# A change to a kernel

A Trainium2 kernel in raw Bass. Each change is traced through the code before it is run; then its result is given, and at the end why.

## The inputs

From the reference program:

~~~python
D_MODEL = 2048
BATCH = 1
SEQ = 512
DEPTH = 1
MEM_LEN = 256
EPS = 1e-6
HG_HEADS = 6
HG_DK = 128
HG_DV = 128
HG_WIDTH = HG_HEADS * HG_DK
HG_CHUNK = 64
DIL_GROUPS = ((128, 1), (512, 4), (2048, 16))
DIL_HEADS_PER_GROUP = 4
DIL_HEADS = DIL_HEADS_PER_GROUP * len(DIL_GROUPS)
DIL_HEAD_DIM = 64
DIL_WIDTH = DIL_HEADS * DIL_HEAD_DIM
DIL_QBLOCK = 128
ALIBI_MAX = 8.0
MEM_HEADS = 4
MEM_HEAD_DIM = 128
MEM_WIDTH = MEM_HEADS * MEM_HEAD_DIM
N_BRANCH = 3
MIX_WIDTH = HG_WIDTH + DIL_WIDTH + MEM_WIDTH
N_IN = 5 * HG_WIDTH + 3 * DIL_WIDTH + MEM_WIDTH + N_BRANCH * D_MODEL
PEER_HEADS = 8
PEER_NKEYS = 128
PEER_N_EXPERTS = PEER_NKEYS * PEER_NKEYS
PEER_HALF = 128
PEER_QDIM = 2 * PEER_HALF
PEER_TOPK = 16
PEER_TBLOCK = 64
kernel_name = "hybrid_hgrn2_dilated_mem_peer_encoder"
_drawn_inputs = setup_inputs
def setup_inputs(seed: int = 0) -> dict:
    key = jax.random.key(seed)
    ks = jax.random.split(key, 20)
    f32 = jnp.float32
    def nrm(k, shape, scale):
        return jax.random.normal(k, shape, f32) * scale
    D = D_MODEL
    return {
        "x": nrm(ks[0], (BATCH, SEQ, D), 1.0),
        "mem": nrm(ks[1], (BATCH, MEM_LEN, D), 1.0),
        "g_mix": 1.0 + nrm(ks[2], (DEPTH, D), 0.02),
        "w_in": nrm(ks[3], (DEPTH, D, N_IN), D ** -0.5),
        "b_gate": nrm(ks[4], (DEPTH, N_BRANCH * D), 0.02),
        "lb_fwd_logits": nrm(ks[5], (DEPTH + 1, HG_WIDTH), 0.1),
        "lb_bwd_logits": nrm(ks[6], (DEPTH + 1, HG_WIDTH), 0.1),
        "g_hgrn": 1.0 + nrm(ks[7], (DEPTH, HG_DV), 0.02),
        "w_mem_kv": nrm(ks[8], (DEPTH, D, 2 * MEM_WIDTH), D ** -0.5),
        "g_mem": 1.0 + nrm(ks[9], (DEPTH, D), 0.02),
        "w_up": nrm(ks[10], (DEPTH, MIX_WIDTH, D), MIX_WIDTH ** -0.5),
        "w_out": nrm(ks[11], (DEPTH, D, D), D ** -0.5),
        "g_ffn": 1.0 + nrm(ks[12], (DEPTH, D), 0.02),
        "w_peer_q": nrm(ks[13], (DEPTH, D, PEER_HEADS * PEER_QDIM), D ** -0.5),
        "peer_sub_keys": nrm(ks[14], (DEPTH, 2, PEER_NKEYS, PEER_HALF), PEER_HALF ** -0.5),
        "peer_u": nrm(ks[15], (DEPTH, PEER_N_EXPERTS, D), D ** -0.5),
        "peer_v": nrm(ks[16], (DEPTH, PEER_N_EXPERTS, D), 0.5),
        "g_final": 1.0 + nrm(ks[17], (D,), 0.02),
    }
def setup_inputs(seed=0):
    import zlib
    import numpy as np
    out = dict(_drawn_inputs(seed))
    spreads = {}
    factors = {'b_gate': 5.08, 'g_hgrn': 14.327, 'g_mem': 7.655, 'g_final': 7.988, 'g_ffn': 3.147}
    for name, (base, spread) in spreads.items():
        noise = np.random.default_rng([zlib.crc32(name.encode()), seed]).standard_normal(out[name].shape)
        drawn = base * np.exp(spread * noise) if base else spread * noise
        out[name] = __import__('jax').numpy.asarray(drawn.astype(out[name].dtype))
    for name, factor in factors.items():
        out[name] = (out[name] * factor).astype(out[name].dtype)
    return out
~~~

## The kernel

This version passes the check below. Parts that the changes do not touch are left out, as marked.

~~~python
from contextlib import ExitStack
import concourse.bass as bass
from concourse import mybir
ALU = mybir.AluOpType
ACT = mybir.ActivationFunctionType
F32 = mybir.dt.float32
F32R = mybir.dt.float32r
U32 = mybir.dt.uint32
I32 = mybir.dt.int32
AX_X = mybir.AxisListType.X
P = 128
D = 2048
KT = D // P
T = 512
# ... lines 15 to 24 left out
NK = 128
LEVELS = [64, 32, 16, 8, 4, 2, 1]
HT = 8
HW = HT * P
DMW = T + 3 * P
# ... lines 30 to 51 left out
TD = T - P
# ... lines 53 to 60 left out
TG = TD // P
NE = NK * NK
HID_BLOCK = 16
ROW_BUFS = 3
ROW_LAG = 4
# ... lines 66 to 72 stand in the diff
DILATIONS = (1, 4, 16)
REACH = 64
C_ID, C_ONE, C_DM = 0, P, 2 * P
C_SCAN = C_DM + 3 * DMW
C_IOTA = C_SCAN + TT * (P + 1)
C_IO16 = C_IOTA + P
C_SL = C_IO16 + TOPK
NCONST = C_SL + 12
# ... lines 81 to 86 left out
class Steps:
    def __init__(self, sem, names, base=0):
        self.sem, self.names, self.n = sem, list(names), len(names)
        self.where = {s: k + 1 for k, s in enumerate(self.names)}
        self.base, self.next = base, 0
        assert len(self.where) == self.n
    def done(self, instruction, name):
        assert self.names[self.next % self.n] == name, (self.names[self.next % self.n], name)
        self.next += 1
        instruction.then_inc(self.sem, 1)
    def at(self, name, it=0):
        return it * self.n + (self.base + self.where[name])
    def wait(self, eng, name, it=0):
        eng.wait_ge(self.sem, self.at(name, it))
    def wait_iterations(self, eng, it):
        eng.wait_ge(self.sem, it * self.n + self.base)
def norm_names(r):
    act = ["sqrt"] + [f"hi{k}" for k in range(KT)]
    xn, lo = [f"xn{k}" for k in range(KT)], [f"lo{k}" for k in range(KT)]
# ... lines 106 to 142 left out
def gathers_at():
    at = {}
# ... lines 145 to 158 left out
TRIPLES = [(tt, a) for tt in range(TT) for a in range(2)]
# ... lines 160 to 193 left out
def topk_names():
# ... lines 195 to 200 left out
    return dve + ["sub", "hi", "lo", "hif", "lof", "eq0", "pr0", "out0", "eq1", "pr1", "out1"]
def encoder_block_kernel(nc, x_t, mem_t, const, level_mask, params, sub_keys_t,
                         w_kv, w_in, w_up, w_out, w_pq, w_u, w_v, out_t):
    ctx = ExitStack()
    with ctx:
        def sb(name, shape, dt=F32):
            return ctx.enter_context(nc.sbuf_tensor(name, shape, dt))
        def sem(name):
            return ctx.enter_context(nc.semaphore(name))
# ... lines 210 to 214 left out
        act_dram = dram("gelu_scratch", [NK, P, T])
        gates_dram = dram("gate_matrix_scratch", [NK, P, TD])
        v_rows = dram("expert_rows_scratch", [NE, D])
        extra_dram = dram("extra_tokens_scratch", [3, EXTRA, P])
# ... lines 219 to 226 stand in the diff
            return early_a[:, k] if k < 2 else early_b[:, k - 2]
        cst = sb("constants", [P, NCONST])
        lmask = sb("level_masks", [P, 7, P], I32)
        prm = sb("parameters", [P, NPRM])
        lbt = sb("lower_bounds", [P, HG, 4])
        small = sb("small", [P, 160])
        WA = 15400
        arena = sb("arena", [P, WA])
        arena_at = nc.sbuf_base - 4 * WA
        ident = cst[:, C_ID:C_ID + P]
        ones = cst[:, C_ONE:C_ONE + P]
        dist = cst[:, C_DM:C_DM + 3 * DMW].rearrange("p (g w) -> p g w", g=3)
        scan_ones = cst[:, C_SCAN:C_SCAN + TT * (P + 1)]
        iota = cst[:, C_IOTA:C_IOTA + P]
        iota16 = cst[:, C_IO16:C_IO16 + TOPK]
        psum = ctx.enter_context(nc.psum_tensor("banks", [P, 8, T], F32))
        bank = [psum[:, b] for b in range(8)]
# ... lines 244 to 248 left out
        half_done = sem("half_done")
# ... lines 250 to 280 left out
        gates_added = [sem(f"gates_added{t}") for t in range(TG)]
        gelu_out = [sem(f"gelu_out{b}") for b in range(2)]
# ... lines 283 to 305 left out
        t_hi = sem("quarter_sum_hi")
        t_lo = sem("quarter_sum_lo")
        pair_sum = sem("pair_weight_sum")
# ... lines 309 to 315 stand in the diff
        summed = [sem(f"squares_summed{r}") for r in range(4)]
        norm_constants = sem("norm_constants")
        means = sem("means_of_squares")
        norm = [tuple(Steps(sem(f"norm_{e}{r}"), n) for e, n in zip(("act", "dve"), norm_names(r)))
                for r in range(4)]
        odd_low = {r: Steps(sem(f"norm_pool{r}"), [f"lo{k}" for k in range(1, KT, 2)]) for r in (0, 2)}
# ... lines 322 to 345 left out
        def carve(at, *shape):
            n = 1
            for k in shape:
                n *= k
            assert at + n <= WA, (at, shape)
            v = arena[:, at:at + n]
            names = "abcd"[:len(shape)]
            if len(shape) > 1:
                v = v.rearrange(f"p ({' '.join(names)}) -> p {' '.join(names)}",
                                **{k: s for k, s in zip(names[:-1], shape[:-1])})
            return v
# ... lines 357 to 427 left out
        sel = a(3, TT, P)
# ... lines 429 to 431 left out
        tab = cst[:, C_DM:C_DM + 3 * DMW]
# ... lines 433 to 442 left out
        skt = tab[:, 1024:1024 + 2 * NK].rearrange("p (a b) -> p a b", a=2)
        eg = qpt
        y = carve(0, KT, T)
# ... lines 446 to 463 stand in the diff
        rows = a(ROW_BUFS, D)
        gsb = early_b[:].rearrange("p a b -> p (a b)").rearrange("p (r j t) -> p r j t", r=2, j=4)
        agb = tab[:, 0:4 * TD].rearrange("p (a b) -> p a b", a=4)
# ... lines 467 to 470 left out
        gate_index = tab[:, 4 * TD + 5 * P:4 * TD + (5 + TG) * P].bitcast(U32).rearrange("p (a b) -> p a b", a=TG)
        per_extra = tab[:, 4 * TD + (5 + TG) * P:4 * TD + (5 + TG) * P + 4 * E_SLOTS]\
# ... lines 473 to 478 left out
        extra_sums = [early_a[:].rearrange("p a b -> p (a b)"), eg.rearrange("p a b -> p (a b)")]
        extra_turns = [bank[VALUE_BANK[2 + h]][:, TD:T].rearrange("p (k t) -> p k t", t=EXTRA) for h in range(TURNS)]
        gate_place = sw.rearrange("p a b c -> p (a b c)")[:, 0:TG * P].rearrange("p (a b) -> p a b", a=TG)
# ... lines 482 to 510 left out
        def _(sp):
            def stream(w, first):
                skip = 4 if first == 0 else 0
                for s in range(skip):
                    sp.dma_start(raw[s][:], w[s]).then_inc(w_loaded[s], 16)
                with sp.Fori(skip // 4, w.shape[0] // 4) as i:
                    for s in range(4):
                        sp.wait_ge(w_lo_made, 4 * i + (first + s - 3))
                        sp.dma_start(raw[s][:], w[4 * i + s]).then_inc(w_loaded[s], 16)
            zeros = early_b[:].rearrange("p a b -> p (a b)").rearrange("p (j t) -> p j t", j=HT)
            row_pieces = v_rows.rearrange("(jb jl i) (kt d) -> jb kt i jl d", jl=HT, i=P, d=P)
            def stream_and_move(w, first, pieces):
                for n in range(w.shape[0]):
                    s = n % 4
                    sp.wait_ge(w_lo_made, first + n - 3)
                    sp.dma_start(raw[s][:], w[n]).then_inc(w_loaded[s], 16)
                    if w is w_in and n in range(24, 40):
                        sp.wait_ge(zeros_made, 1)
                        sp.dma_start(gates_dram[HT * (n - 24):HT * (n - 23)].rearrange("j p t -> p j t"), zeros)\
                            .then_inc(gates_zeroed, 16)
                    if n < len(pieces):
                        q = pieces[n]
                        if q >= 4:
                            sp.wait_ge(v_moved[q % 4], 16 * (q // 4))
                        sp.dma_start(row_pieces[q // KT, q % KT], w_v[q]).then_inc(v_moved[q % 4], 16)
            def load_pair(i):
                def load(name, half):
                    sp.dma_start(raw[raw_of[name]][:], w_u[4 * i + (2 * PAIRS_FROM + half)])\
                        .then_inc(w_loaded[raw_of[name]], 16)
                if isinstance(i, int) and i == 0:
                    for s, name in enumerate(("11", "12", "21", "22")):
                        sp.wait_ge(w_lo_made, 2 * (C_U + PAIRS_FROM) + s - 3)
                        load(name, s)
                else:
                    sp.wait_ge(pair_sum, 4 * i + 3)
                    load("11", 0)
# ... lines 547 to 553 stand in the diff
                    sp.dma_start(raw[s][:], w[s]).then_inc(w_loaded[s], 16)
                def gates(r):
                    sp.dma_start(gsb[:, r, :, 0:TV], gates_dram[4 * r:4 * r + 4][:, :, 0:TV].rearrange("j p t -> p j t"))\
                        .then_inc(gates_read[r], 16)
                def residual(part):
                    two = slice(2 * part, 2 * part + 2)
                    sp.dma_start(yv[:, two], res_dram[two].rearrange("k p t -> p k t")).then_inc(residual_in[part], 16)
                sp.wait_ge(pair_sum, 4 * PAIRS + 3)
                load(0)
# ... lines 563 to 577 stand in the diff
                        sp.wait_ge(value_low, by_dve + 1)
                    else:
                        sp.wait_ge(w_lo_made, by_pool + (first + 1))
                for n in range(4, KT):
                    low_made(0, n - 4)
                    sp.dma_start(raw[n % 4][:], w[n]).then_inc(w_loaded[n % 4], 16)
                    for part in {4: (0,), 5: (1,), 6: (2, 3), 7: (4,), 8: (5,), 9: (6,), 10: (7,)}.get(n, ()):
                        residual(part)
                with sp.Fori(1, w.shape[0] // KT) as s:
                    for x in range(KT):
                        if x < 4:
                            sp.wait_ge(w_lo_made, (KT - DVE_LOWS) * s + (first + x - len(FIRST_DVE_LOWS)))
                        else:
                            low_made(s, x - 4)
                        sp.dma_start(raw[x % 4][:], w[KT * s + x]).then_inc(w_loaded[x % 4], 16)
# ... lines 593 to 608 left out
        def _(pool):
            def low_halves(first, end):
                with pool.Fori(first // 4, end // 4) as i:
                    for s in range(4):
                        pool.wait_ge(w_hi_made, 4 * i + (s + 1))
                        nc.gpsimd.tensor_tensor(wlo[s][:], raw[s][:], whi[s][:], ALU.subtract).then_inc(w_lo_made, 1)
            def odd_tiles(r, src, his, lows):
                for k in range(1, KT, 2):
                    norm[r][0].wait(pool, f"hi{k}")
# ... lines 618 to 625 left out
            def add_gate(tt, e):
                if tt == 0 and e == 0:
                    pool.wait_ge(sparse_index, N_INDEX)
                    pool.wait_ge(gates_zeroed, 16 * NK // HT)
# ... lines 630 to 639 left out
            pool.dma_start(extra_dram[2], sel[last_tokens, 2, TG - 1]).then_inc(extra_out, 16)
# ... lines 641 to 645 left out
            def gather_extra_act(j):
                if j == 0:
                    pool.wait_ge(extra_in, 16)
                    for b in range(2):
                        pool.wait_ge(gelu_out[b], 16 * (NK // 2) + 16)
# ... lines 651 to 678 left out
        def _(act):
            A = nc.scalar
            def round_half(q, s, first=False):
# ... lines 682 to 684 left out
                A.activation(whi[s][:], raw[s][:], ACT.Copy).then_inc(w_hi_made, 1)
            def ahead(n, i, per, part):
                m = 2 * n + 4 + part
# ... lines 688 to 690 left out
            for b in range(2):
                act.dma_start(src_mem[:, HT * b:HT * b + HT], mem_t[:, HT * b:HT * b + HT]).then_inc(mem_in[b], 16)
            act.dma_start(cst[:, 0:C_DM], const[:, 0:C_DM]).then_inc(consts_in, 16)
            act.dma_start(prm[:], params).then_inc(consts_in, 16)
            for b in range(2):
                act.dma_start(src_x[:, HT * b:HT * b + HT], x_t[:, HT * b:HT * b + HT]).then_inc(x_in[b], 16)
            act.dma_start(cst[:, C_DM:NCONST], const[:, C_DM:NCONST]).then_inc(masks_in, 16)
            act.dma_start(lmask[:], level_mask).then_inc(masks_in, 16)
            act.sem_inc(acc_free, 2)
            act.sem_inc(acc2_free, 2)
            for s_ in (*gate_out, dil_out, hg_out, *gelu_out):
                act.sem_inc(s_, 16)
# ... lines 703 to 709 stand in the diff
                    act.wait_ge(summed[r], k - n + 1)
                A.activation(square_slot(r, k, width), src[:, k], ACT.Square).then_inc(squared[r], 1)
            def norm_root(r, width):
                act.wait_ge(means, 2 * r + 1)
# ... lines 714 to 719 left out
            def norm_hi(r, src, k, out):
                norm[r][1].wait(act, f"xn{k}")
                norm[r][0].done(A.activation(out, src, ACT.Copy), f"hi{k}")
            for k in range(KT):
                if k % HT == 0:
                    round_half(0, k // HT, first=True)
                    act.wait_ge(mem_in[k // HT], 16)
# ... lines 727 to 737 left out
            norm[0][1].wait(act, f"lo{KT - 2}")
            odd_low[0].wait(act, f"lo{KT - 1}")
            for c in range(N_KV):
# ... lines 741 to 744 left out
                A.activation(kvm[:, c], acc[c % 2][:, 0:MEM], ACT.Copy).then_inc(acc_free, 1)
                ahead(c, 0, 2, 1)
                if c < 3:
                    for k in range((0, 6, 11)[c], (6, 11, KT)[c]):
                        if k % HT == 0:
                            act.wait_ge(x_in[k // HT], 16)
# ... lines 751 to 754 left out
            norm[1][1].wait(act, f"lo{KT - 1}")
            with act.Fori(0, N_MQ // 2) as i:
                for u in range(2):
                    ahead(C_MQ + u, i, 2, 0)
                    chunk_ready(C_MQ + u, i, 2)
                    A.activation(qm[:, 2 * i + u], acc[u][:], ACT.Copy).then_inc(acc_free, 1)
                    ahead(C_MQ + u, i, 2, 1)
            def gate_chunk_out(n, i, per, b, waited):
                act.wait_ge(gate_out[b], waited + 16)
                A.activation(gst[:, b], acc[n % 2][:], ACT.Copy).then_inc(acc_free, 1)
# ... lines 765 to 788 left out
            for i in range(DIL_S):
                first = C_D + i * N_D
                def exponentials(q):
# ... lines 792 to 794 left out
                    for g in range(3):
                        lo, hi = (P * v for v in key_tiles(g, TRIPLES[q][0]))
# ... lines 797 to 832 left out
            act.wait_ge(gates_zeroed, 16 * NK // HT)
            act.dma_start(early_a[:], mix_dram[0:2].rearrange("k p t -> p k t")).then_inc(mix_in[0], 16)
            act.dma_start(early_b[:], mix_dram[2:HT].rearrange("k p t -> p k t")).then_inc(mix_in[0], 16)
            def hg_head(p, v, last=False):
# ... lines 837 to 839 left out
                for c in range(N_HGC - 1):
# ... lines 841 to 844 left out
                    if c == 0:
                        hd.wait_iterations(act, i)
                        A.activation(hq, a_[:], ACT.Copy).then_inc(acc_free, 1)
                    elif c == 1:
                        A.activation(hv, a_[:], ACT.Copy).then_inc(acc_free, 1)
# ... lines 850 to 912 left out
            def mix_high(k):
                if k in (0, HT):
                    act.wait_ge(mix_in[k // HT], 32 if k == 0 else 16)
                if k == KT - 1:
                    hd.wait(act, "o2", HG - 1)
                A.activation(xhi[:, k], mix_tile(k), ACT.Copy).then_inc(mix_hi, 1)
# ... lines 919 to 948 left out
            for k in range(KT):
# ... lines 950 to 952 left out
                A.activation(xhi[:, k], merged[:, k], ACT.Copy).then_inc(merged_hi, 1)
# ... lines 954 to 975 left out
            norm[2][1].wait(act, f"lo{KT - 2}")
            odd_low[2].wait(act, f"lo{KT - 1}")
# ... lines 978 to 981 left out
            def query_chunk(u, i):
                chunk_ready(C_PQ + u, i, 2)
                A.activation(qpt[:, u], acc[u][:], ACT.Copy).then_inc(acc2_free, 1)
# ... lines 985 to 997 left out
            def expert_chunk(c, i, per, beside=None, after=None, staging=eg):
# ... lines 999 to 1006 left out
                act.wait_ge(gelu_out[u], i * (8 * per) + 16 * (c // 2) + 16)
                A.activation(staging[:, u], acc[n % 2][:], ACT.Gelu).then_inc(acc2_free, 1)
                ahead(n, i, per, 1)
                act.wait_ge(acc2_free, i * per + (2 * PH + c + 3))
                act.dma_start(act_dram[i * per + c], staging[:, u]).then_inc(gelu_out[u], 16)
# ... lines 1012 to 1019 left out
            A.activation(sel[:, 2], sel[:, 2], ACT.Exp).then_inc(gate_exp, 1)
            expert_chunks(U_1, U_2)
            def operand_hi(i, u, name):
                n = operand_number(i, u, name)
                if name in raw_of:
                    act.wait_ge(w_loaded[raw_of[name]], 64 * i + 16 * (pair_load + u) + 16)
                else:
                    act.wait_ge(pair_sum, 16 * i + (4 * (u + 1) + int(name[1])))
                if isinstance(n, int) and n <= 4:
                    act.wait_ge(half_done, 2 * (C_U + PAIRS_FROM) + n - 4)
                else:
                    act.wait_ge(pair_done, n - 4)
                A.activation(whi[operand_slot(u, name)][:], operand_source(name), ACT.Copy).then_inc(pair_hi, 1)
            def last_chunk_ahead(c, names, beside=None):
                operand_hi(0, 0, names[0])
                if beside is not None:
                    beside()
                chunk_ready(C_U + c, 0, 2)
                act.wait_ge(gelu_out[c % 2], 16 * (c // 2) + 16)
                A.activation(eg[:, c % 2], acc[c % 2][:], ACT.Gelu).then_inc(acc2_free, 1)
                operand_hi(0, 0, names[1])
                act.wait_ge(acc2_free, 2 * PH + c + 3)
                act.dma_start(act_dram[c], eg[:, c % 2]).then_inc(gelu_out[c % 2], 16)
# ... lines 1043 to 1056 stand in the diff
            def load_gelu(s, k):
                act.dma_start(agb[:, k % 4, 0:TV], act_dram[8 * s + k, :, 0:TV]).then_inc(gelu_in[k % 4], 16)
            def hidden(s, k, half):
                act.wait_ge(hid_product, 8 * s + (k + 1))
                A.activation(xhi[:, 8 * half + k, 0:TV], product_at(s, k), ACT.Copy).then_inc(hid_hi, 1)
            def gelu_after_product(k):
                act.wait_ge(hid_product, k + 1)
                load_gelu((k + 4) // 8, (k + 4) % 8)
                if k % 4 == 3:
                    load_gates(1, k // 4)
            def value_hi(s):
                act.wait_ge(w_loaded[s], 16 * (2 * C_V // 4) + 16)
# ... lines 1069 to 1117 stand in the diff
            for k in range(4):
                load_gelu(0, k)
            for u in range(4):
                pair(PAIRS // 4 - 1, u, u == 3)
            for b in range(2):
                act.wait_ge(gelu_out[b], 16 * (NK // 2) + 16)
            def sub_block(s, par, prepare, more):
                for x in range(KT):
                    if prepare and x in prepared_at(s):
                        k = prepared_at(s).index(x)
                        hidden(s + 1, k, 1 - par)
# ... lines 1129 to 1135 left out
                    if isinstance(s, int) and s == 15:
                        if x == 0:
                            act.wait_ge(rows_added, E_SLOTS + P)
                            for c in range(4):
                                A.activation(saved[:, T * c:T * c + T], bank[4 + c], ACT.Copy).then_inc(sparse_saved, 1)
# ... lines 1141 to 1162 left out
        @block.vector
        def _(dve):
            V = nc.vector
            for s_ in (dd.sem, hd.sem, tk.sem):
# ... lines 1167 to 1173 stand in the diff
            V.memset(epsilon, EPS).then_inc(norm_constants, 1)
            def sum_tile(r, k, width):
                dve.wait_ge(squared[r], k + 1)
                if k == 0:
# ... lines 1178 to 1203 left out
            def norm_rest(r, src, width, gcol, his=None, lows=None):
# ... lines 1205 to 1210 left out
                def lo(k):
                    na_.wait(dve, f"hi{k}")
# ... lines 1213 to 1238 left out
            V.memset(early_b[:], 0.0).then_inc(zeros_made, 1)
# ... lines 1240 to 1308 left out
            for i in range(DIL_S):
# ... lines 1310 to 1317 left out
                def maxima(q):
                    tt, a_ = TRIPLES[q]
                    u = q % 2
                    for g in range(3):
                        lo, hi = (P * v for v in key_tiles(g, tt))
# ... lines 1323 to 1334 left out
                def weights(q):
# ... lines 1336 to 1345 left out
                    for g in range(3):
                        lo, hi = (P * v for v in key_tiles(g, TRIPLES[q][0]))
# ... lines 1348 to 1378 left out
            def hg_head(pair, v, last=False):
                i = 2 * pair + v
                hd.done(V.tensor_copy(hpar, lbt[:, i]), "par")
                for d in range(2):
                    dve.wait_ge(acc_free, pair * (2 * N_H) + (C_H + N_H * v + 2 + d + 3))
# ... lines 1384 to 1480 left out
            def mix_low(k):
                dve.wait_ge(mix_hi, k + 1)
                V.tensor_tensor(xlo[:, k], mix_tile(k), xhi[:, k], ALU.subtract).then_inc(mix_lo, 1)
# ... lines 1484 to 1492 left out
            def merged_low(k):
                dve.wait_ge(merged_hi, k + 1)
                V.tensor_tensor(xlo[:, k], merged[:, k], xhi[:, k], ALU.subtract).then_inc(merged_lo, 1)
            def merge_tile(u, i, last=False):
                j = 2 * i + u
                between = merged_low if last else (lambda k: None)
# ... lines 1499 to 1542 left out
            with dve.Fori(0, PH) as i:
# ... lines 1544 to 1584 left out
                tk.done(V.tensor_scalar(phi, pos, 4, None, ALU.logical_shift_right), "hi")
                tk.done(V.tensor_scalar(plo, pos, 15, None, ALU.bitwise_and), "lo")
                tk.wait(dve, "lo", i)
# ... lines 1588 to 1601 left out
            V.reduce_sum(bsum, e, AX_X).then_inc(gate_soft, 1)
# ... lines 1603 to 1605 left out
            V.tensor_tensor(e, e, brcp.unsqueeze(2).broadcast_to([P, TT * PH, TOPK]), ALU.mult).then_inc(gate_soft, 1)
# ... lines 1607 to 1637 left out
            (h11, h12, h21, h22), (l11, l12, l21, l22) = ([quarter(v, a_, b) for a_ in range(2) for b in range(2)]
                                                          for v in (xhi, xlo))
            other = summed_t["t4"][0]
            quarter_step(V.tensor_tensor(other, l22, l12, ALU.subtract))
            for k, part in enumerate(t3_parts):
                four = slice(4 * k, 4 * k + 4)
                quarter_step(V.tensor_tensor(part, h22[:, four], h12[:, four], ALU.subtract))
                quarter_step(V.tensor_tensor(part, part, other[:, four], ALU.add))
            t1, t2, t4 = (summed_t[n][1] for n in ("t1", "t2", "t4"))
            quarter_step(V.tensor_tensor(other, l12, l11, ALU.subtract))
            quarter_step(V.tensor_tensor(t1, h12, h11, ALU.subtract))
            quarter_step(V.tensor_tensor(t1, t1, other, ALU.add))
            assert step[0] == T_READY[0]
            quarter_step(V.tensor_tensor(t2, h22, t1, ALU.subtract))
            quarter_step(V.tensor_tensor(t2, t2, l22, ALU.add))
            assert step[0] == T_READY[1]
            quarter_step(V.tensor_tensor(t4, h21, t2, ALU.subtract))
            quarter_step(V.tensor_tensor(t4, t4, l21, ALU.add))
# ... lines 1656 to 1662 stand in the diff
                    V.tensor_tensor(xlo[:, 4 * k:4 * k + 4, TH:T], t3_parts[k], xhi[:, 4 * k:4 * k + 4, TH:T],
                                    ALU.subtract).then_inc(t_lo, 1)
            def weights_in(i, u, *names):
                for n in names:
                    dve.wait_ge(w_loaded[raw_of[n]], 64 * i + 16 * (pair_load + u) + 16)
            def weight_sum(i, u, k):
                a11, a12, a21, a22 = (raw[s][:] for s in range(4))
                if k == 1:
                    weights_in(i, u, "21", "22")
                    ins = V.tensor_tensor(sums["s1"], a21, a22, ALU.add)
                if k == 2:
                    weights_in(i, u, "11")
                    dve.wait_ge(pair_sum, 16 * i + (4 * (u + 1) + 1))
                    ins = V.tensor_tensor(sums["s2"], sums["s1"], a11, ALU.subtract)
                if k == 3:
                    ins = V.tensor_tensor(sums["s3"], a11, a21, ALU.subtract)
                if k == 4:
                    weights_in(i, u, "12")
                    ins = V.tensor_tensor(sums["s4"], a12, sums["s2"], ALU.subtract)
                ins.then_inc(pair_sum, 1)
            def operand_lo(i, u, name):
                dve.wait_ge(pair_hi, operand_number(i, u, name))
                s = operand_slot(u, name)
                V.tensor_tensor(wlo[s][:], operand_source(name), whi[s][:], ALU.subtract).then_inc(pair_lo, 1)
            weight_sum(0, 0, 1)
# ... lines 1688 to 1739 stand in the diff
                dve.wait_ge(gates_read[k // 4], 16 * s + 16)
                dve.wait_ge(gelu_in[k % 4], 32 * s + 16 * (k // 4 + 1))
                if not isinstance(s, int) or s > 0:
                    dve.wait_ge(hid_lo, 8 * s + k)
                elif k >= 4:
                    dve.wait_ge(hid_lo, (2, 3, 4, 5)[k - 4])
                V.tensor_tensor(product_at(s, k), agb[:, k % 4, 0:TV], gsb[:, k // 4, k % 4, 0:TV], ALU.mult)\
                    .then_inc(hid_product, 1)
            def low_part(s, k, half):
# ... lines 1749 to 1766 stand in the diff
                if e < 0 and n % E_BLOCK == 0:
                    block = slice(n, n + E_BLOCK)
                    dve.wait_ge(extra_act_in[n // E_BLOCK], 16 * E_BLOCK)
# ... lines 1770 to 1790 left out
            def value_low_half(n):
                m = 2 * C_V + n
                dve.wait_ge(w_hi_made, m + 1)
                V.tensor_tensor(wlo[m % 4][:], raw[m % 4][:], whi[m % 4][:], ALU.subtract).then_inc(value_low, 1)
# ... lines 1795 to 1826 left out
        def _(pe):
            M = nc.tensor
# ... lines 1829 to 1857 left out
            def mean_of_squares(r, width, sums):
                last = square_slot(r, KT - 1, width)
# ... lines 1860 to 1875 left out
            def tiles_split(r):
                return lambda k: (odd_low[r] if r in odd_low and k % 2 else norm[r][1]).wait(pe, f"lo{k}")
# ... lines 1878 to 1922 left out
            for k, (h, tt) in enumerate(units):
# ... lines 1924 to 1929 left out
                md.wait(pe, f"sp{h}{tt}")
# ... lines 1931 to 1940 left out
            for i in range(DIL_S):
                first = C_D + i * N_D
                def scores_of(q):
                    tt, a_ = TRIPLES[q]
                    r = slice(64 * a_, 64 * a_ + 64)
                    for g in range(3):
                        lo, hi = (P * v for v in key_tiles(g, tt))
# ... lines 1948 to 1972 left out
                for q, (tt, a_) in enumerate(TRIPLES):
# ... lines 1974 to 1978 left out
                    for g in range(3):
                        dd.wait(pe, f"sp{q}{g}", i)
                        if q:
                            (da if g else dd).wait(pe, f"ev{q - 1}{2 if g else 0}", i)
                        lo, hi = key_tiles(g, tt)
# ... lines 1984 to 1993 left out
                    if a_:
                        if tt >= 2:
                            dd.wait(pe, f"od{tt - 2}", i)
                        for g in range(3):
                            lo, hi = key_tiles(g, tt)
# ... lines 1999 to 2006 left out
            def hg_head(p, v):
# ... lines 2008 to 2019 left out
                for x in range(2 * N_HG_GATES + 2):
# ... lines 2021 to 2052 left out
                    if x == 12:
                        hd.wait(pe, "sb0", i)
                        for tt in range(TT):
                            o = bank[6][:, P * tt:P * tt + P]
                            cols = slice(P * tt, P * tt + P)
# ... lines 2058 to 2125 left out
                chunk_half(C_U, 0, 2, x)
                if x == 0:
                    scores_of(1, PH - 1)
# ... lines 2129 to 2160 stand in the diff
            for u in range(4):
                pair(PAIRS // 4 - 1, u)
            pe.sem_inc(half_done, 4 * PAIRS)
            pe.wait_ge(acc2_free, 2 * PH + PAIRS_FROM + 2)
# ... lines 2165 to 2224 left out
def kernel(**inputs):
# ... lines 2226 to 2230 left out
    def cols(v):
# ... lines 2232 to 2275 left out
~~~

## The check

Each version is built for the chip and then run in the instruction-level simulator with its race detector on. The run must end, and the outputs must be finite and agree with the reference within bounds. A version can fail by a data race, a semaphore race, a deadlock, NaN or inf, wrong values, a read of memory that it has not written, or a refusal by the build. The simulator fills memory that was never written with NaN and refuses most reads of bytes that still belong to an earlier tile.

## Change 1, to the kernel above

~~~diff
--- before.py
+++ after.py
@@ -66,7 +66,8 @@
 N_INDEX = 16
 PAIRS_FROM = U_1 + U_2 + 2
 PAIRS = (NK - PAIRS_FROM) // 2
-SEVEN = ["11", "s2", "12", "s3", "s1", "22", "s4"]
+SEVEN = ["11", "s1", "s2", "12", "s3", "s4", "22"]
+PAIR_BANKS = [(2, 0, 1, 3), (6, 4, 5, 7)]
 TH = T // 2
 assert PAIRS % 4 == 0 and 2 * PAIRS_FROM % 4 == 0
 assert N_MEM_GATES + DIL_S * N_DIL_GATES + HG * N_HG_GATES == N_GATE
@@ -219,8 +220,8 @@
         raw = [sb(f"w_raw{s}", [P, HT, P]) for s in range(4)]
         whi = [sb(f"w_hi{s}", [P, HT, P], F32R) for s in range(4)]
         wlo = [sb(f"w_lo{s}", [P, HT, P], F32R) for s in range(4)]
-        xhi = sb("x_hi", [P, KT, T], F32R)
-        xlo = sb("x_lo", [P, KT, T], F32R)
+        x_split = sb("x_split", [P, 2, KT, T], F32R)
+        xhi, xlo = x_split[:, 0], x_split[:, 1]
         early_a = sb("early_mix_or_gates", [P, 2, T])
         early_b = sb("early_mix_or_one_hots", [P, 6, T])
         def early(k):
@@ -309,7 +310,7 @@
         pair_hi = sem("pair_hi")
         pair_lo = sem("pair_lo")
         pair_done = sem("pair_product_done")
-        pair_copied = sem("pair_first_product_copied")
+        pair_copied = sem("pair_sum_copied_to_next_bank")
         pair_out = sem("pair_result_step")
         pair_gelu = sem("pair_gelu")
         squared = [sem(f"squared{r}") for r in range(4)]
@@ -446,18 +447,15 @@
         a = Area(2 * T)
         operand_t, summed_t = {}, {}
         for n in ("t2", "t1", "t4"):
-            operand_t[n] = [nc.alloc_sbuf_tensor_at(f"{n}_{part}", [P, HT, TH], F32R,
-                                                    offset=arena_at + 4 * (a.at + k * HT * TH))
-                            for k, part in enumerate(("hi", "lo"))]
+            operand_t[n] = nc.alloc_sbuf_tensor_at(f"{n}_split", [P, 2, HT, TH], F32R, offset=arena_at + 4 * a.at)
             summed_t[n] = [a(HT, TH) for _ in range(2)]
-        z75 = carve(a.at + TG * T, 2, TH)
+        c22_parts = carve(a.at + TG * T, 2, TH)
         sums = {n: v.rearrange("p a b -> p (a b)").rearrange("p (k e) -> p k e", e=P) for n, v in
-                (("s2", early_a[:]), ("s3", early_b[:, 0:2]), ("s1", early_b[:, 4:6]))}
+                (("s2", early_a[:]), ("s1", early_b[:, 0:2]), ("s3", early_b[:, 4:6]))}
         sums["s4"] = sums["s2"]
         t3_parts = [tab[:, 0:4 * TH].rearrange("p (k t) -> p k t", k=4),
                     early_b[:, 2:4].rearrange("p a b -> p (a b)").rearrange("p (k t) -> p k t", k=4)]
-        z6_c11 = cst[:, C_SCAN:C_SCAN + 2 * TH].rearrange("p (z t) -> p z t", z=2)
-        first_product = sel[:, 0, 0:2].rearrange("p a b -> p (a b)")
+        shared_parts = cst[:, C_SCAN:C_SCAN + 2 * TH].rearrange("p (z t) -> p z t", z=2)
         quads = eg.rearrange("p a b -> p (a b)").rearrange("p (h c t) -> p c h t", h=2, c=2)
         a = Area(2 * T)
         yv = a(KT, T)
@@ -547,7 +545,7 @@
                     load("21", 2)
                     sp.wait_ge(pair_sum, 4 * i + 4)
                     load("12", 1)
-                    sp.wait_ge(pair_lo, 7 * i + 6)
+                    sp.wait_ge(pair_lo, 7 * i + 7)
                     load("22", 3)
             def stream_values(w, first):
                 def load(s):
@@ -563,15 +561,15 @@
                 load(2)
                 for t in range(TG):
                     sp.wait_ge(gates_added[t], 16 * P)
-                sp.wait_ge(pair_lo, 7 * PAIRS + 4)
+                sp.wait_ge(pair_lo, 7 * PAIRS + 2)
                 gates(0)
+                sp.wait_ge(pair_sum, 4 * PAIRS + 4)
+                load(1)
                 sp.wait_ge(pair_lo, 7 * PAIRS + 5)
                 gates(1)
-                sp.wait_ge(pair_sum, 4 * PAIRS + 4)
-                load(1)
-                sp.wait_ge(pair_lo, 7 * PAIRS + 6)
+                sp.wait_ge(pair_lo, 7 * PAIRS + 7)
                 load(3)
-                sp.wait_ge(pair_done, 7 * PAIRS - 2)
+                sp.wait_ge(pair_done, 7 * PAIRS - 4)
                 def low_made(s, x):
                     by_dve, by_pool = lows_before(s, x)
                     if isinstance(s, int) and s == 0 and x in FIRST_DVE_LOWS or not isinstance(s, int) and x < DVE_LOWS:
@@ -703,7 +701,6 @@
             for s_ in (gates_made, score_saved):
                 act.sem_inc(s_, 1)
             act.sem_inc(pair_gelu, 3)
-            act.sem_inc(pair_copied, 1)
             def square_tile(r, src, k, width):
                 n = square_slots(r)
                 if k >= n and not (r < 2 and k == KT - 1):
@@ -1043,14 +1040,14 @@
             def quarter_sums_hi():
                 for k, n in enumerate(("t1", "t2", "t4")):
                     act.wait_ge(t_step, T_READY[k])
-                    A.activation(operand_t[n][0][:], summed_t[n][1], ACT.Copy).then_inc(t_hi, 1)
+                    A.activation(operand_t[n][:, 0], summed_t[n][1], ACT.Copy).then_inc(t_hi, 1)
             def third_sum_hi():
                 act.wait_ge(half_done, 2 * (C_U + PAIRS_FROM) - 1)
                 for k in range(2):
                     A.activation(xhi[:, 4 * k:4 * k + 4, TH:T], t3_parts[k], ACT.Copy).then_inc(t_hi, 1)
             quarter_sums_hi()
-            last_chunk_ahead(PAIRS_FROM - 2, ("11", "s2"))
-            last_chunk_ahead(PAIRS_FROM - 1, ("12", "s3"), third_sum_hi)
+            last_chunk_ahead(PAIRS_FROM - 2, ("11", "s1"))
+            last_chunk_ahead(PAIRS_FROM - 1, ("s2", "12"), third_sum_hi)
             def load_gates(s, r):
                 act.dma_start(gsb[:, r, :, 0:TV], gates_dram[bass.ds(8 * s + 4 * r, 4)][:, :, 0:TV].rearrange("j p t -> p j t"))\
                     .then_inc(gates_read[r], 16)
@@ -1069,49 +1066,60 @@
                 act.wait_ge(pair_done, 7 * PAIRS - 3 + s)
                 A.activation(whi[s][:], raw[s][:], ACT.Copy).then_inc(w_hi_made, 1)
             def pair(i, u, last=False):
+                a, b, c, d = PAIR_BANKS[u % 2]
                 def done(j):
                     act.wait_ge(pair_done, 28 * i + (7 * u + j))
                 def result(j):
-                    act.wait_ge(pair_out, 16 * i + (4 * (u + 1) + j))
-                def gelu(out, src):
-                    A.activation(out, src, ACT.Gelu).then_inc(pair_gelu, 1)
+                    act.wait_ge(pair_out, 24 * i + (6 * (u + 2) + j))
+                def gelu(v):
+                    A.activation(v, v, ACT.Gelu).then_inc(pair_gelu, 1)
+                def copy(into, of):
+                    A.activation(into, bank[of][:], ACT.Copy).then_inc(pair_copied, 1)
                 following = (i + 1, 0) if u == 3 else (i, u + 1)
                 done(1)
-                act.wait_ge(pair_out, 16 * i + (4 * u + 1))
-                A.activation(first_product, bank[4][:, 0:TH], ACT.Copy).then_inc(pair_copied, 1)
-                operand_hi(i, u, "s1")
+                copy(bank[b][:], a)
+                operand_hi(i, u, "s3")
+                done(2)
+                copy(shared_parts.rearrange("p z t -> p (z t)"), d)
+                operand_hi(i, u, "s4")
+                done(3)
+                copy(bank[c][:], b)
                 operand_hi(i, u, "22")
-                operand_hi(i, u, "s4")
-                result(1)
-                act.wait_ge(gelu_out[0], 64 * i + 16 * (PAIRS_FROM // 2 + u) + 16)
-                gelu(quads[:, 0, 0], z6_c11[:, 1])
                 if last:
                     act.sem_inc(w_hi_made, 4 * PAIRS)
                     for k in range(4):
                         gelu_after_product(k)
+                else:
+                    operand_hi(*following, "11")
+                result(1)
+                gelu(quads[:, 0, 0])
+                if last:
                     value_hi(0)
+                    done(5)
                     for k in range(2):
                         hidden(0, k, 0)
+                else:
+                    operand_hi(*following, "s1")
+                result(3)
+                gelu(quads[:, 1, 1])
+                if last:
+                    hidden(0, 2, 0)
+                    hidden(0, 3, 0)
                     value_hi(1)
-                    for k in range(2, 8):
+                    for k in range(4, 8):
                         hidden(0, k, 0)
-                        if k >= 4:
-                            gelu_after_product(k)
+                        gelu_after_product(k)
                     value_hi(2)
-                    value_hi(3)
                 else:
-                    operand_hi(*following, "11")
                     operand_hi(*following, "s2")
-                result(3)
-                gelu(quads[:, 1, 1], quads[:, 1, 1])
-                if not last:
                     operand_hi(*following, "12")
-                    operand_hi(*following, "s3")
-                result(4)
-                gelu(eg.rearrange("p a b -> p (a b)")[:, TH:3 * TH], eg.rearrange("p a b -> p (a b)")[:, TH:3 * TH])
+                result(6)
+                gelu(eg.rearrange("p a b -> p (a b)")[:, TH:3 * TH])
                 act.wait_ge(pair_gelu, 12 * i + (3 * (u + 1) + 3))
                 for b in range(2):
-                    act.dma_start(act_dram[8 * i + (PAIRS_FROM + 2 * u + b)].rearrange("p (h t) -> p h t", h=2), quads[:, b])                        .then_inc(gelu_out[b], 16)
+                    act.dma_start(act_dram[8 * i + (PAIRS_FROM + 2 * u + b)].rearrange("p (h t) -> p h t", h=2), quads[:, b]).then_inc(gelu_out[b], 16)
+                if last:
+                    value_hi(3)
             with act.Fori(0, PAIRS // 4 - 1) as i:
                 for u in range(4):
                     pair(i, u)
@@ -1167,7 +1175,7 @@
                 dve.sem_inc(s_, 1)
             dve.sem_inc(up.sem, 2 * len(UP))
             dve.sem_inc(out_read, 2)
-            dve.sem_inc(pair_out, 4)
+            dve.sem_inc(pair_out, 12)
             dve.sem_inc(pair_sum, 4)
             dve.sem_inc(pair_lo, 7)
             V.memset(one_over_d, 1.0 / D).then_inc(norm_constants, 1)
@@ -1656,7 +1664,7 @@
             assert step[0] == T_READY[2]
             for k, n in enumerate(("t1", "t2", "t4")):
                 dve.wait_ge(t_hi, k + 1)
-                V.tensor_tensor(operand_t[n][1][:], summed_t[n][1], operand_t[n][0][:], ALU.subtract).then_inc(t_lo, 1)
+                V.tensor_tensor(operand_t[n][:, 1], summed_t[n][1], operand_t[n][:, 0], ALU.subtract).then_inc(t_lo, 1)
             def third_sum_low():
                 for k in range(2):
                     dve.wait_ge(t_hi, 4 + k)
@@ -1688,52 +1696,66 @@
             weight_sum(0, 0, 2)
             operand_lo(0, 0, "11")
             weight_sum(0, 0, 3)
+            operand_lo(0, 0, "s1")
             operand_lo(0, 0, "s2")
             third_sum_low()
             operand_lo(0, 0, "12")
-            operand_lo(0, 0, "s3")
-            def pair(i, u, last=False, between=lambda: None):
+            def pair(i, u, last=False):
+                a, b, c, _ = (bank[n][:].rearrange("p (z t) -> p z t", z=2) for n in PAIR_BANKS[u % 2])
                 def done(j):
                     dve.wait_ge(pair_done, 28 * i + (7 * u + j))
                 def result(j):
-                    dve.wait_ge(pair_out, 16 * i + (4 * (u + 1) + j))
-                def stored(b):
-                    dve.wait_ge(gelu_out[b], 64 * i + 16 * (PAIRS_FROM // 2 + u) + 16)
-                def add(out, x, banks):
-                    V.tensor_tensor(out, x, banks, ALU.add).then_inc(pair_out, 1)
-                def both(b):
-                    return bank[b][:].rearrange("p (z t) -> p z t", z=2)
+                    dve.wait_ge(pair_out, 24 * i + (6 * (u + 2) + j))
+                def stored(n):
+                    dve.wait_ge(gelu_out[n], 64 * i + 16 * (PAIRS_FROM // 2 + u) + 16)
+                def add(out, x, y_):
+                    V.tensor_tensor(out, x, y_, ALU.add).then_inc(pair_out, 1)
+                def add_halves(out, banks):
+                    V.reduce_sum(out, banks.rearrange("p z t -> p t z"), AX_X).then_inc(pair_out, 1)
+                def c12():
+                    done(6)
+                    add(shared_parts, shared_parts, c)
+                    result(4)
+                    add(quads[:, 0, 1], shared_parts[:, 0], shared_parts[:, 1])
                 following = (i + 1, 0) if u == 3 else (i, u + 1)
-                operand_lo(i, u, "s1")
                 weight_sum(i, u, 4)
+                operand_lo(i, u, "s3")
+                operand_lo(i, u, "s4")
                 operand_lo(i, u, "22")
-                done(3)
-                dve.wait_ge(pair_copied, 4 * i + (u + 2))
-                dve.wait_ge(pair_gelu, 12 * i + (3 * u + 1))
-                add(z6_c11, first_product.unsqueeze(1).broadcast_to([P, 2, TH]), both(5))
-                operand_lo(i, u, "s4")
                 if last:
                     dve.sem_inc(w_lo_made, 4 * PAIRS)
-                    between()
+                    for k in range(4):
+                        product(0, k)
+                done(4)
+                stored(0)
+                add_halves(quads[:, 0, 0], a)
+                if not last:
+                    operand_lo(*following, "11")
+                done(5)
+                dve.wait_ge(pair_copied, 12 * i + (3 * u + 2))
+                add(c22_parts, shared_parts, b)
+                stored(1)
+                result(2)
+                add(quads[:, 1, 1], c22_parts[:, 0], c22_parts[:, 1])
+                if last:
+                    low_part(0, 0, 0)
+                    for k in range(1, 5):
+                        low_part(0, k, 0)
+                        product(0, k + 3)
+                    c12()
+                    for k in range(5, 8):
+                        low_part(0, k, 0)
                 else:
-                    operand_lo(*following, "11")
                     weight_sum(*following, 1)
                     weight_sum(*following, 2)
-                done(5)
-                result(1)
-                add(z75, z6_c11[:, 0:1].broadcast_to([P, 2, TH]), both(6))
-                stored(1)
-                result(2)
-                add(quads[:, 1, 1], z75[:, 0], bank[6][:, TH:T])
+                    operand_lo(*following, "s1")
+                    c12()
+                    operand_lo(*following, "s2")
+                    weight_sum(*following, 3)
+                done(7)
+                add_halves(quads[:, 1, 0], b)
                 if not last:
-                    weight_sum(*following, 3)
-                    operand_lo(*following, "s2")
                     operand_lo(*following, "12")
-                done(7)
-                stored(0)
-                add(eg.rearrange("p a b -> p (a b)")[:, TH:3 * TH].rearrange("p (z t) -> p z t", z=2), z75, both(7))
-                if not last:
-                    operand_lo(*following, "s3")
             def product(s, k):
                 if isinstance(s, int) and s == 0 and k == 0:
                     dve.wait_ge(extra_out, 48)
@@ -1749,18 +1771,11 @@
                 dve.wait_ge(hid_hi, 8 * s + (k + 1))
                 V.tensor_tensor(xlo[:, 8 * half + k, 0:TV], product_at(s, k), xhi[:, 8 * half + k, 0:TV], ALU.subtract)\
                     .then_inc(hid_lo, 1)
-            def first_hidden():
-                for k in range(4):
-                    product(0, k)
-                for k in range(8):
-                    low_part(0, k, 0)
-                    if 1 <= k < 5:
-                        product(0, k + 3)
             with dve.Fori(0, PAIRS // 4 - 1) as i:
                 for u in range(4):
                     pair(i, u)
             for u in range(4):
-                pair(PAIRS // 4 - 1, u, u == 3, first_hidden)
+                pair(PAIRS // 4 - 1, u, u == 3)
             def add_row(n):
                 dve.wait_ge(rows_in[n % ROW_BUFS], 16 * (n // ROW_BUFS) + 16)
                 e = n - E_SLOTS
@@ -2129,32 +2144,38 @@
             take_acc2(C_U + 1, 0, 2)
             chunk(C_U + 1, 0, 2)
             expert_chunks(2, PAIRS_FROM - 2)
-            def product_of(i, u, name, out, k0, b0, his=xhi, los=xlo):
+            for n in PAIR_BANKS[1][1:3]:
+                M.matmul(bank[n][:], xhi[:, KT - 1, 0:P], xhi[:, KT - 1], start=True, stop=True)
+            def product_of(i, u, name, into, k0, b0, split=x_split, fresh=False):
                 pe.wait_ge(pair_lo, operand_number(i, u + 1, name))
                 s = operand_slot(u, name)
                 cols = slice(b0, b0 + TH)
+                first_half = bank[into][:, 0:TH]
+                both = bank[into][:].rearrange("p (z t) -> p z t", z=2)
                 for k in range(HT):
-                    h, l = his[:, k0 + k, cols], los[:, k0 + k, cols]
-                    M.matmul(out, whi[s][:, k], h, start=k == 0, stop=False)
-                    M.matmul(out, whi[s][:, k], l, start=False, stop=False)
-                    ins = M.matmul(out, wlo[s][:, k], h, start=False, stop=k == HT - 1)
+                    M.matmul(both, whi[s][:, k], split[:, :, k0 + k, cols], start=fresh and k == 0, stop=False,
+                             skip_group_check=True)
+                    ins = M.matmul(first_half, wlo[s][:, k], split[:, 0, k0 + k, cols], start=False, stop=k == HT - 1,
+                                   skip_group_check=True)
                 ins.then_inc(pair_done, 1)
             def pair(i, u):
-                def result(j):
-                    pe.wait_ge(pair_out, 16 * i + (4 * u + j))
-                pe.wait_ge(pair_copied, 4 * i + (u + 1))
-                product_of(i, u, "11", bank[4][:, 0:TH], 0, 0)
+                a, b, c, d = PAIR_BANKS[u % 2]
+                def copied(j):
+                    pe.wait_ge(pair_copied, 12 * i + (3 * u + j))
+                pe.wait_ge(pair_out, 24 * i + (6 * u + 6))
+                product_of(i, u, "11", a, 0, 0, fresh=True)
+                pe.wait_ge(t_lo, 1)
+                product_of(i, u, "s1", d, 0, 0, operand_t["t1"], fresh=True)
                 pe.wait_ge(t_lo, 2)
-                result(1)
-                product_of(i, u, "s2", bank[5][:, 0:TH], 0, 0, *operand_t["t2"])
-                product_of(i, u, "12", bank[5][:, TH:T], HT, 0)
+                copied(1)
+                product_of(i, u, "s2", b, 0, 0, operand_t["t2"])
+                product_of(i, u, "12", a, HT, 0)
                 pe.wait_ge(t_lo, 5)
-                result(3)
-                product_of(i, u, "s3", bank[6][:, 0:TH], 0, TH)
-                product_of(i, u, "s1", bank[6][:, TH:T], 0, 0, *operand_t["t1"])
-                result(4)
-                product_of(i, u, "22", bank[7][:, 0:TH], 0, 0, *operand_t["t4"])
-                product_of(i, u, "s4", bank[7][:, TH:T], HT, TH)
+                copied(3)
+                product_of(i, u, "s3", b, 0, TH)
+                product_of(i, u, "s4", c, HT, TH)
+                pe.wait_ge(pair_out, 24 * i + (6 * (u + 2) + 2))
+                product_of(i, u, "22", b, 0, 0, operand_t["t4"])
             with pe_loop(0, PAIRS // 4 - 1) as i:
                 for u in range(4):
                     pair(i, u)
~~~

### Trace

1. Hunks, in order.
 - `SEVEN` is reordered and `PAIR_BANKS` is added: (2,0,1,3) and (6,4,5,7).
 - `x_split` replaces two tensors and becomes `xhi`/`xlo` views.
 - `pair_copied` is renamed.
 - `operand_t[n]` is one [P,2,HT,TH] tensor. `c22_parts` takes z75's place, `s1`/`s3` swap places in `early_b`, and `shared_parts` takes z6_c11's place.
 - SP waits change: `pair_lo` 7i+7, 7·PAIRS+2/+5/+7, and `pair_done` 7·PAIRS-4.
 - ACT loses one initial `pair_copied` and has new hi orders and a new `pair`. DVE seeds `pair_out` with 12 and has a new `pair`.
 - PE has two filler matmuls into banks 4 and 5, 512-column products and a new `pair`.

2. Algebra. s1=A21+A22, t1=B12-B11, s2=s1-A11, t2=B22-t1, s3=A11-A21, t3=B22-B12, s4=A12-s2, t4=B21-t2.
 - Bank a holds 11, then adds 12: C11.
 - Bank b is a copy of 11 plus s2·t2. It is copied to c, then adds s3·t3. b plus d (s1·t1) is C22.
 - c plus s4·B22 plus d is C12. b plus 22·t4 is C21.
 - Each bank's halves are summed at the end, and `wlo` times the high part lands in the first half. Values hold if "22" enters b only after C22 has read it: `pe.wait_ge(pair_out, 24 * i + (6 * (u + 2) + 2))` is that add.

3. Written bits. Do the start=False products into b and c accumulate onto ACT's data?
 - An ACT write leaves the bits alone, as the Trainium skill's PSUM page states, so an earlier matmul must have set all 512 columns.
 - In banks 4 and 5 the fillers do so with start=True across T, on 128 stationary columns. Banks 0 and 1 should be `acc`, filled with T-wide chunks; its definition is left out.
 - Later pairs never use start=True on b or c. In a and d, `fresh and k == 0` writes both halves first, and the `wlo` matmul then adds. The bits stay right.

4. Filler operands: `xhi[:, KT - 1]` is tile 15. `third_sum_hi` writes tiles 0 to 7 only, so nothing conflicts. Earlier readers of banks 4 and 5 are in left-out lines. The score readers precede `gate_exp`, and the later Gelus return `acc2_free` to PE.

5. Counts.
 - `pair_out`: six DVE increments per pair, seed 12. The last of pair v gives 6v+18, and PE at pair u waits 6u+6, which is pair u-2 finished. Pairs 0 and 1 wait 6 and 12, met by the seed; pair 2 waits 18, pair 0's last add. An iteration is 24.
 - `pair_copied`: three per pair, no seed, waits 3u+1, 3u+2 and 3u+3.
 - `pair_gelu`: seed 3, three per pair, and the DMA waits 3(u+1)+3. All agree.

6. Bank conflicts inside a pair.
 - After done 1 ACT reads a while PE fills d. PE enters b and re-enters a only after `copied(1)`.
 - ACT reads d after done 2 while PE is in b or a. It reads b and writes c after done 3 while PE is in a. `copied(3)` guards s3 and s4.
 - DVE reads a after 4, b after 5 (PE in c), c after 6 (PE in b), and b after 7. The next pair uses the other four banks. Clean.

7. SBUF hazards.
 - `shared_parts`: ACT's write of the next pair follows `result(6)`, later than DVE's last read. DVE reads it after `pair_copied` 3u+2.
 - `c12` reads back its own sum after `result(4)`, and `c22_parts` after `result(2)`. This explicit wait (or an explicit drain) is needed, since the automatic DRAIN after every DVE op does not protect a read-after-write, as the Vector engine page of the Trainium skill warns.
 - `quads[:, 0, 0]` follows `stored(0)` and `quads[:, 1, 1]` follows `stored(1)`. The middle flat range TH:3TH is written after both.
 - `sums["s4"]` over `s2`: `operand_lo` of s2 precedes `weight_sum(i, u, 4)`, and lo s4 precedes the next s2.

8. Operand order. ACT highs are 11,s1,s2,12 ahead, then s3,s4,22, then the next 11,s1,s2,12. DVE lows are the same and match `SEVEN`. Slot reuse waits n-4: s3 (5) needs product 1, s4 needs 2, 22 needs 3. The last four numbers, 7·PAIRS-3 to 7·PAIRS, match `value_hi(s)`.

9. SP.
 - "11" and "21" reload after sum 3, with lo "11" before it. "12" reloads after sum 4, with lo "12" before it. "22" reloads at 7i+7, the previous pair's low number 7.
 - At the end `gates(0)` covers `early_b` floats 0 to 1535, where s1 (0 to 1023) lies. 7·PAIRS+2 is the last s1 low.
 - `gates(1)` covers 1536 to 3071, with s3 at 2048. +5 is the s3 low.
 - Residuals cover 1024 to 9215: t2 (1024 to 5119) and t1 (5120 to 9215). The last s2 product is 7(PAIRS-1)+3 = 7·PAIRS-4, and s1 is earlier. Closed.

10. `rows` starts at 9216, over t4 (to 13311) and `c22_parts` (14848 to 15359). Product 22 is now last, where t4's product used to be sixth. The gather's wait is left out. The old z75 was read after done 7 as well, so a wait covering it by completion would cover both; a bare `pair_out` number would not.

11. Deadlock, middle trip.
 - ACT takes the next 11 after 22 (product 4 done), then `result(1)`. It then waits for the next s1, made by DVE after add 3. DVE needs done 5 and copy 2, both already possible.
 - PE's 22 waits for add 2. ACT's s2 needs product 6 and 12 needs product 7, while DVE reaches add 6 without lo 12. No cycle.

12. Last pair.
 - DVE does products 0 to 3 and adds 1 to 3. ACT does `result(1)`, `value_hi(0)`, `done(5)`, hidden 0 and 1, then `result(3)` and hidden 2 and 3.
 - Low parts 0 and 1 allow product 4 (`hid_lo` 2). Hidden 4 needs product 4. Low part 4 needs hidden 4, behind `value_hi(1)` with product 5 done and raw 1 loaded. Hidden 5 to 7 follow products 5 to 7, and `value_hi(2)` needs product 6.
 - `hidden` overwrites `xhi` tiles 0 to 7, last read by s3 (product 5), hence `done(5)`. s4 reads tiles 8 to 15.
 - Value banks: if `VALUE_BANK` held 4 or 5 early, late DVE reads would clash. `bank[4 + c]` holding the sparse rows suggests the values use 0 to 3, which pair u=2 left before these low parts. The definition is left out.

13. Legality. Each DVE add has one PSUM input. ACT writes PSUM in F32. The moving operand is 2×256 = 512 and its output is one bank. `c22_parts` ends at 13312+1536+512 = 15360, below 15400. `shared_parts` needs 512 and the scan ones have 4·129 = 516. The first trip's t waits (1, 2, 5) match the order t1, t2, t4, third sum.

14. Weighing. No printed line fails. The riskiest new access is accumulating onto ACT-written banks, closed by the fillers and `copied(1)`/`copied(3)`. What remains are unseen waits for `rows` and the early value banks, where a race would appear. The forecast is a pass.

Verdict before the run: it passes the check (chance of passing: 80 in 100).

### Result

The version passed the check. It also gave the right result on a Trainium2 chip.

## Why change 1 passed

A near version failed with a data race:

~~~text
RaceCondition: Single-core race (core 0)
WRITE(w_hi3) without proper synchronization with prior op READ(w_hi3) which is PE instruction #9442, but this WRITE is only synchronized with PE instructions through #9440.
Prior Instruction I-18364 :  PE Matmult out=[dt.float32@banks_set+2560:[[4096, 128], [1, 512]]] in=[dt.float32r@x_split_set+7680:[[16384, 128], [1, 512]], dt.float32r@w_hi3_set+896:[[1024, 128], [1, 128]]] start_tensor_calc=True stop_tensor_calc=True tile_size=(128, 128) tile_position=(0, 0) 
[cut]
~~~

From that version to this one:

~~~diff
--- before.py
+++ after.py
@@ -2146,5 +2146,5 @@
             expert_chunks(2, PAIRS_FROM - 2)
             for n in PAIR_BANKS[1][1:3]:
-                M.matmul(bank[n][:], whi[3][:, HT - 1], xhi[:, KT - 1], start=True, stop=True)
+                M.matmul(bank[n][:], xhi[:, KT - 1, 0:P], xhi[:, KT - 1], start=True, stop=True)
             def product_of(i, u, name, into, k0, b0, split=x_split, fresh=False):
                 pe.wait_ge(pair_lo, operand_number(i, u + 1, name))
~~~

The fillers could most easily have broken over who next overwrites the tile they read. They carry no semaphore increment, so only a later increment on PE can cover them.

In the near version the stationary operand was `whi[3][:, HT - 1]`. ACT refills the high slots ahead of the pairs. For n <= 4 the only wait of `operand_hi` on PE is on `half_done`, `2 * (C_U + PAIRS_FROM) + n - 4`, which counts work issued before the fillers; its other wait is for its source, `w_loaded` or `pair_sum`. The message fits: output offset 2560 is bank 5, `x_split` offset 7680 is tile 15, and `w_hi3` offset 896 is `HT - 1`. The write was ordered only through PE instruction 9440, while the read is 9442. The writer is not named; likely it is the fourth operand, "12", from `last_chunk_ahead`, since `operand_slot` is not printed.

This version reads `xhi[:, KT - 1, 0:P]` and so adds no reader of `whi`. `third_sum_hi` touches tiles 0 to 7. The printed later writer of tile 15 is `hidden` with half 1, after ACT's `pair_done` waits in `pair`. The Trainium skill's TensorE page says matmuls complete in program order, so those increments cover the fillers. Their purpose also holds: they set the written bits of banks 4 and 5 before start=False products add onto ACT's copies.

The trace in hindsight. The forecast was right. Steps 3 and 4 decided it: the fillers set the bits, and their operand is not rewritten by `third_sum_hi`. One sentence of step 13 is inexact: not each DVE add has one PSUM input, since the third and fifth (into `quads[:, 1, 1]` and `quads[:, 0, 1]`) read only SBUF. At most one is what legality needs, so the conclusion stands. No other step is contradicted by the printed code. Step 4 was thin: it did not name `hidden` with half 1 as the later writer of tile 15, nor ask why the filler avoids `whi`. Left-out lines or guesses carried banks 0 and 1 in step 3, the earlier readers of banks 4 and 5 in step 4, the `rows` wait in step 10 and `VALUE_BANK` in step 12. The pass settles these for the checker. The right result on a Trainium2 chip is separate evidence and shows that its run came out right.

To carry over. When a matmul without an increment is added only to set PSUM's written bits, find the next writer of each operand it reads and check that this writer waits on an increment attached to a matmul (or a drain) issued after it on PE, not on one issued before.
